# A change to a kernel

A Trainium2 kernel in raw Bass. Each change is traced through the code before it is run; then its result is given, and at the end why.

## The inputs

From the reference program:

~~~python
D_MODEL = 1024
BATCH = 1
SEQ = 256
DEPTH = 2
HEAD_DIM = 64
CHUNK = 64
FOX_HEADS = 4
FOX_BLOCK = 128
GLA_HEADS = 4
GLA_LOWRANK = 16
GLA_TAU = 16.0
RET_HEADS = 4
ROPE_THETA = 10000.0
SSD_HEADS = 8
SSD_GROUPS = 2
SSD_STATE = 64
SSD_CONV = 4
SSD_INNER = SSD_HEADS * HEAD_DIM
SSD_CONV_CH = SSD_INNER + 2 * SSD_GROUPS * SSD_STATE
FOX_W = FOX_HEADS * HEAD_DIM
GLA_W = GLA_HEADS * HEAD_DIM
RET_W = RET_HEADS * HEAD_DIM
N_BRANCH = 4
FFN_HIDDEN = ((8 * D_MODEL + 3 * 256 - 1) // (3 * 256)) * 256
NORM_EPS = 1e-6
IN_SPLITS = (FOX_W, FOX_W, FOX_W, FOX_HEADS,
             GLA_W, GLA_W, GLA_W, GLA_LOWRANK, GLA_W,
             RET_W, RET_W, RET_W, RET_W,
             SSD_INNER, SSD_CONV_CH, SSD_HEADS,
             N_BRANCH * D_MODEL)
N_IN = sum(IN_SPLITS)
N_BRANCHES = 4
BRANCH_WIDTH = D_MODEL // N_BRANCHES
MOBA_HEADS = 4
MOBA_HEAD_DIM = BRANCH_WIDTH // MOBA_HEADS
MOBA_BLOCK = 256
MOBA_TOPK = 3
Q_BLOCK = 128
CONV_WIDTH = 3
DIFF_HEADS = 4
def setup_inputs(seed=0):
    out = dict(first_inputs(seed))
    for name, value in second_inputs(seed + 1).items():
        if name != "x":
            out[name + "_2"] = value
    return out
def setup_inputs(seed=0):
    import zlib
    import numpy as np
    out = dict(_drawn_inputs(seed))
    spreads = {}
    factors = {'fox_qn': 3.825,
     'fox_kn': 5.695,
     'gla_norm': 2.858,
     'ret_norm': 2.851,
     'ssd_conv_b': 3.059,
     'diff_lambda_2': 2.89,
     'ssd_norm': 2.985,
     'diff_subln_g_2': 3.668,
     'pool_scale_2': 2.999,
     'ffn_norm_g_2': 2.861}
    for name, (base, spread) in spreads.items():
        noise = np.random.default_rng([zlib.crc32(name.encode()), seed]).standard_normal(out[name].shape)
        drawn = base * np.exp(spread * noise) if base else spread * noise
        out[name] = jnp.asarray(drawn.astype(out[name].dtype))
    for name, factor in factors.items():
        out[name] = (out[name] * factor).astype(out[name].dtype)
    return out
~~~

## The kernel

This version passes the check below. Parts that the changes do not touch are left out, as marked.

~~~python
import math
from contextlib import ExitStack
import numpy as np
import concourse.bass as bass
from concourse import mybir
F32 = mybir.dt.float32
F32R = mybir.dt.float32r
I32 = mybir.dt.int32
U32 = mybir.dt.uint32
ALU = mybir.AluOpType
ACT = mybir.ActivationFunctionType
AX = mybir.AxisListType.X
P = 128
D = 1024
S = 256
KT = D // P
NT = S // P
L1 = 2
HD = 64
RH = 4
# ... lines 21 to 26 stand in the diff
HI = 3
BIG = 3.0e38
# ... lines 29 to 36 left out
def constants():
    a = np.arange(P)
    j, t = a[:, None], a[None, :]
    parts = [
# ... lines 41 to 49 left out
        ("half", (j // 64 == np.arange(2)[None]) * 1.0),
# ... lines 51 to 56 stand in the diff
    for name, m in parts:
        CST[name] = (at, m.shape[1])
        at += m.shape[1]
    return np.concatenate([m.astype(np.float32) for _, m in parts], 1)
# ... lines 61 to 93 left out
def program(nc, a, out, stop=99):
    ctx = ExitStack()
    with ctx:
# ... lines 97 to 101 left out
        top = [base + (-base) % 64]
        def sb(name, shape, dtype=F32, at=None):
            size = int(np.prod(shape[1:])) * 4
            if at is None:
                at = top[0]
                top[0] += size + (-size) % 32
                assert top[0] <= base + room, (name, top[0] - base, room)
            return nc.alloc_sbuf_tensor_at(name, shape, dtype, offset=at)
        ring_at = top[0]
        raw = sb("raw", [P, RAW, 2048])
        lo = sb("w_lo", [P, RAW, 2048], F32R, at=ring_at)
        hi = sb("w_hi", [P, HI, 2048], F32R)
        xhi = sb("xhi", [P, 10, S], F32R)
        xlo = sb("xlo", [P, 10, S], F32R)
        x = sb("x", [P, NT, D])
        u_at = top[0]
# ... lines 118 to 120 left out
        ghi = sb("ghi", [P, 2, NT, P], F32R, at=u_at)
# ... lines 122 to 127 stand in the diff
        fgain = sb("fgain", [P, D], at=g_at + 16384)
        NC = max(v[0] + v[1] for v in CST.values())
        cst = sb("cst", [P, NC])
        def C(name, lo_=0, n=None):
            at, w = CST[name]
            return cst[:, at + lo_:at + (w if n is None else lo_ + n)]
        cols1 = sb("cols1", [P, L1, 60])
        cols2 = sb("cols2", [P, L1, 25])
# ... lines 136 to 141 left out
        nstat = sb("nstat", [P, 8])
# ... lines 143 to 151 left out
        E = sb("E", [P, 6, 256])
# ... lines 153 to 166 left out
        top[0] = type1_at
        router = sb("router", [P, KT, NE])
        wgrp = sb("wgrp", [64, L1, 4, 64])
        biasT = sb("biasT", [P, 8, S])
# ... lines 171 to 179 stand in the diff
        plT = sb("plT", [64, 4, S], at=u_at + 4 * 2560 + 2048)
        onehot = sb("onehot", [33, 384], at=g_at + 24576)
# ... lines 182 to 193 stand in the diff
        X = [4, 5, 6, 7]
        scratch = nc.dram_tensor("bias_rows", (8, 384), F32, kind="Internal").ap()
        def sem(name):
            return ctx.enter_context(nc.semaphore(name))
        full = [sem(f"bank_full{i}") for i in range(8)]
        free = [sem(f"bank_free{i}") for i in range(8)]
        raw_full = [sem(f"raw_full{i}") for i in range(RAW)]
        hi_ready = sem("hi_ready")
        lo_ready = sem("lo_ready")
        w_used = sem("w_used")
        x_loaded, cst_loaded, par_loaded = sem("x_loaded"), sem("cst_loaded"), sem("par_loaded")
        par2_loaded, rows_out, bias_in, fgain_in, stored = (sem(n) for n in
            ("par2_loaded", "bias_rows_out", "bias_in", "final_gain_in", "stored"))
# ... lines 207 to 213 stand in the diff
                     conv_out=3, conv_exp=3, xbc=3, ssd_c=1, ssd_x=1, cb=1, ssd_p=8, ssd_dx=2, z_exp=1, y_ssd=1,
# ... lines 215 to 217 left out
        T = {name: sem(name) for name in STEPS}
        def at(name, l, n=1):
            return l * STEPS[name] + n
        uses, fulls = [0] * 8, [0] * 8
        USE, FULL, CH, FFB = {}, {}, {}, {}
        def claim(key, *banks, streamed=False):
            for b in banks:
                uses[b] += 1
                USE[key, b] = uses[b]
                if not streamed:
                    fulls[b] += 1
                    FULL[key, b] = fulls[b]
        phases = []
# ... lines 231 to 235 left out
        phases = phases[:2 * stop]
        c = ffb = 0
        XREADY = []
        last_x = None
        for k in phases:
# ... lines 241 to 246 left out
            if k[0] in ("mix1", "mix2"):
# ... lines 248 to 263 left out
                last_x = [(b, USE[(k, "out"), b] + 1) for b in range(4)]
            else:
                J = FFJ[k[0]]
# ... lines 267 to 283 stand in the diff
            return USE[key, b] + 1
        def fl(key, b):
# ... lines 286 to 294 stand in the diff
            dn(0, 0, 4)
            n = (J - 3) // 2
# ... lines 297 to 302 left out
            for j in range(1 + 2 * n, J - 1):
                u0(j + 1, 0, 2 + 3 * j)
# ... lines 305 to 312 stand in the diff
            def slot(c, it=0, eo=0, per=0):
                if c >= RAW:
                    sp.wait_ge(w_used, c - RAW + 1 + 6 * it + per * eo)
                return c % RAW
# ... lines 317 to 332 left out
            def feed_forward(c0, J, wa, wb, wd, eo=0, per=0):
                va, vb = (w.rearrange("(k p) n -> p k n", p=P) for w in (wa, wb))
                def up(j, it, c, k0):
                    s = slot(c0 + c, it, eo, per)
                    dst = raw[:, s, :].rearrange("p (k n) -> p k n", k=4)
                    f = j * FB + it * (2 * FB)
                    sp.dma_start(dst[:, :, 0:FB], va[:, k0:k0 + 4, bass.ds(f, FB)]).then_inc(raw_full[s], 16)
                    sp.dma_start(dst[:, :, FB:2 * FB], vb[:, k0:k0 + 4, bass.ds(f, FB)]).then_inc(raw_full[s], 16)
                def down(j, it, c):
                    s = slot(c0 + c, it, eo, per)
                    for i in range(2):
                        f = j * FB + i * P + it * (2 * FB)
                        sp.dma_start(raw[:, s, 1024 * i:1024 * i + 1024], wd[bass.ds(f, P), :]).then_inc(raw_full[s], 16)
                walk(sp, J, lambda j, it, c: up(j, it, c, 0), lambda j, it: None,
                     lambda j, it, c: up(j, it, c, 4), down)
            for k in phases:
# ... lines 349 to 366 left out
                elif k[0] == "ffn1":
                    feed_forward(c0, FFJ[k[0]], a["w_ffn_in"][l][:, 0:FH1], a["w_ffn_in"][l][:, FH1:2 * FH1], a["w_ffn_out"][l])
                elif k[0] == "ffn2":
# ... lines 370 to 379 stand in the diff
        @block.tensor
        def _(pe):
            mm = nc.tensor.matmul
            ident = C("ident")
            def tr(dst, src):
                return nc.tensor.transpose(dst, src, ident)
            def gemm_half(banks, c, k0, start, stop, it=0, eo=0, per=0):
                s, h = c % RAW, c % HI
                pe.wait_ge(lo_ready, c + 1 + 6 * it + per * eo)
                for k in range(4):
                    for t in range(NT):
                        tok = slice(t * P, t * P + P)
                        wh, wl = (w[:, i, k * 512:k * 512 + 512] for w, i in ((hi, h), (lo, s)))
                        mm(bank[banks[t]][:, :], xhi[:, k0 + k, tok], wh, start=start and k == 0, stop=False)
                        mm(bank[banks[t]][:, :], xlo[:, k0 + k, tok], wh, start=False, stop=False)
                        last = mm(bank[banks[t]][:, :], xhi[:, k0 + k, tok], wl, start=False, stop=stop and k == 3)
                last.then_inc(w_used, 1)
# ... lines 397 to 416 left out
            def norm(k, n):
                pe.wait_ge(norm_h, 2 * n + 2)
                for i in range(4):
                    transposes_to(k, X[i], [hrow[:, t, (2 * i + kk) * P:(2 * i + kk + 1) * P] for kk in range(2) for t in range(NT)])
# ... lines 421 to 634 left out
            def mixer(k):
# ... lines 636 to 692 left out
                for b in range(4):
                    pe.wait_ge(free[b], use((k, "out"), b))
                for i in range(4):
# ... lines 696 to 726 stand in the diff
                if k[0] == "norm":
                    norm(k, n)
# ... lines 729 to 733 left out
                else:
                    b, key = X[0], (k, "router")
                    for i in range(4):
                        pe.wait_ge(free[X[i]], ev(("norm", k[1], "moe"), X[i]))
                    for t in range(NT):
                        for kt in range(KT):
                            for j, xx in enumerate((xhi, xlo)):
# ... lines 741 to 748 stand in the diff
            def link(ins):
                links[0] += 1
                ins.then_inc(act_link, 1)
                act.wait_ge(act_link, links[0])
# ... lines 753 to 759 stand in the diff
                    act.wait_ge(w_used, c - HI + 1 + 6 * it + per * eo)
                go(hi[:, c % HI, :], raw[:, c % RAW, :], ACT.Copy).then_inc(hi_ready, 1)
            def rsqrt(dst, src, n, eps, done):
                link(go(dst, src, ACT.Ln, scale=1.0 / n, bias=eps))
                go(dst, dst, ACT.Exp, scale=-0.5).then_inc(done, 1)
            def norm(k, n, ready):
# ... lines 766 to 773 left out
                for i in range(4):
                    b = X[i]
                    act.wait_ge(full[b], fl(k, b))
                    for j in range(2):
                        kt = 2 * i + j
                        last = go(xhi[:, kt, :], bank[b][:, j * 256:j * 256 + 256], ACT.Copy, scale=gain_col(k, kt))
                    last.then_inc(norm_hi, 1)
# ... lines 781 to 787 stand in the diff
                go(dst[:, P:3 * P], bank[b][:, P:3 * P], ACT.Exp, bias=small[:, 17 + 2 * h:18 + 2 * h],
                   accum_out=small[:, 36 + h:37 + h]).then_inc(free[b], 1)
            def evac(key, b, dst, src, f=ACT.Copy, **kw):
                go(dst, src, f, **kw).then_inc(free[b], 1)
            def gemm_out(k, n):
                first = k[0] == "mix1"
                mixb = 8 if first else 5
                act.wait_ge(w_used, CH[k] + 2 * n + 2)
# ... lines 796 to 802 left out
            def wait_full(key, b):
                act.wait_ge(full[b], fl(key, b))
# ... lines 805 to 947 left out
            def mixer(k):
# ... lines 949 to 957 left out
                for pos in range(2 * nb, 2 * nb + ny):
                    conv(c0 + pos + 2)
                for i in range(4):
# ... lines 961 to 986 stand in the diff
                last = go(rot[:, i], ang[:, i], ACT.Sin)
# ... lines 988 to 994 left out
            for k, ready in zip(phases, XREADY):
# ... lines 996 to 998 left out
                elif k[0] in ("mix1", "mix2"):
                    if k == ("mix2", 0):
                        act.wait_ge(setup2_v, 1)
                        go(lam[:, :, 0:2], lam[:, :, 0:2], ACT.Exp).then_inc(setup_s, 1)
# ... lines 1003 to 1005 left out
                else:
                    act.wait_ge(route_m, 1)
# ... lines 1008 to 1016 stand in the diff
            V = nc.vector
            def link(ins):
                links[0] += 1
# ... lines 1020 to 1026 stand in the diff
                                ALU.subtract).then_inc(lo_ready, 1)
            def lo_tiles(b, hi_sem, hi_val, i, gain):
                dve.wait_ge(hi_sem, hi_val)
                for j in range(2):
                    kt = 2 * i + j
                    src = bank[b][:, j * 256:j * 256 + 256]
# ... lines 1033 to 1036 left out
            def norm(k, n):
                l, f = k[1], k[2]
                dve.wait_ge(norm_rstd, n + 1)
                for t in range(NT):
                    if f is None:
                        if t == 0:
# ... lines 1043 to 1054 stand in the diff
                dve.wait_ge(full[b], fl(key, b))
            def out_of(k, n):
                for t in range(NT):
                    dve.wait_ge(free[gbank(n, t)], ev((k, "gemm", n), gbank(n, t)))
            def maxima(key, b, h, name, l, n):
                wait_full(key, b)
                V.tensor_reduce(small[:, 16 + 2 * h:17 + 2 * h], bank[b][:, 0:P], AX, ALU.max, negate=True)
                V.tensor_reduce(small[:, 17 + 2 * h:18 + 2 * h], bank[b][:, P:3 * P], AX, ALU.max, negate=True).then_inc(T[name], 1)
# ... lines 1063 to 1073 left out
            def two(ap):
                return ap.rearrange("p (t n) -> p t n", t=2)
# ... lines 1076 to 1202 left out
                            last = V.tensor_scalar(kT[:, g, :], E[:, 5, :], C("half", g, 1), None, ALU.mult)
# ... lines 1204 to 1319 left out
            def mixer(k):
# ... lines 1321 to 1332 left out
                for br in range(4):
# ... lines 1334 to 1339 left out
                    for t in range(NT):
                        for n in range(2):
# ... lines 1342 to 1344 left out
                            V.tensor_tensor(dst, bank[b][:, :], gg, ALU.mult).then_inc(free[b], 1)
# ... lines 1346 to 1350 left out
                dve.wait_ge(w_used, c0 + pos)
                for t in range(NT):
                    for n in range(2):
# ... lines 1354 to 1390 stand in the diff
            V.memset(epst[:, 1:2], 1e-5)
# ... lines 1392 to 1422 left out
            for k in phases:
# ... lines 1424 to 1448 left out
                    mixer(k)
# ... lines 1450 to 1479 stand in the diff
            G = nc.gpsimd
            links = [0]
            loads = [0, 0]
            def link(ins):
                links[0] += 1
                ins.then_inc(pool_link, 1)
                pool.wait_ge(pool_link, links[0])
# ... lines 1487 to 1577 left out
            for k, ready in zip(phases, XREADY):
# ... lines 1579 to 1592 left out
                elif k[0] == "mix2":
                    if k[1] == 0:
                        pool.wait_ge(free[X[0]], ev("bias_rows", X[0]))
                        pool.dma_start(scratch, tabT[0:8, :]).then_inc(rows_out, 16)
# ... lines 1597 to 1602 stand in the diff
FFJ = {"ffn1": FH1 // FB, "ffn2": FH1 // FB, "moe": FH2 // FB}
# ... lines 1604 to 1626 left out
~~~

## The check

Each version is built for the chip and then run in the instruction-level simulator with its race detector on. The run must end, and the outputs must be finite and agree with the reference within bounds. A version can fail by a data race, a semaphore race, a deadlock, NaN or inf, wrong values, a read of memory that it has not written, or a refusal by the build. The simulator fills memory that was never written with NaN and refuses most reads of bytes that still belong to an earlier tile. The race detector takes semaphore waits and drains, with what follows from them, as order. Queue order serves between TensorE's matmuls and transposes, except in the row-tile case below; on another engine it does not order a compute instruction's write after an earlier compute instruction's read, whatever the distance. It also counts as data races, when nothing orders them, two engines on one PSUM bank and 32-partition quadrant, reads included; two matmuls from different row tiles of one tiling mode into one bank and quadrant; and two Pool instructions in which different Q7 cores both read or both write the same 16 partitions, the cores being counted from each operand's start partition. A wait on an engine's compute instruction covers its earlier compute instructions. Most reads of SBUF or PSUM bytes last written under another tensor's name are refused, padding included.

## Change 1, to the kernel above

~~~diff
--- before.py
+++ after.py
@@ -21,6 +21,8 @@
 FH1 = 2816
 FH2 = 3584
 NE = 8
+MORE = (2 * S) // (P + 1)
+JOBS = NE + MORE + 1
 FB = 256
 BLK = 512
 RAW = 6
@@ -51,6 +53,8 @@
         ("halfs", (j // 64 == np.arange(2)[None]) * 0.125),
         ("quarter", (j // 32 == np.arange(4)[None]) * 32 ** -0.5),
         ("experts", np.zeros((P, 1)) + np.arange(NE)[None]),
+        ("countdown", np.zeros((P, 1)) + NE - np.arange(NE)[None]),
+        ("slots", np.zeros((P, 1)) + np.arange(P)[None]),
         ("freq", np.zeros((P, 1)) + (np.float32(10000.0) ** (-np.arange(32, dtype=np.float32) / np.float32(32)))[None]),
     ]
     at = 0
@@ -122,6 +126,10 @@
         glo = sb("glo", [P, 2, NT, P], F32R, at=u_at + 2048)
         silu = sb("silu", [P, NT, FB], at=u_at + 4096)
         gprod = sb("gprod", [P, NT, FB], at=u_at + 6144)
+        pick = sb("pick", [P, NT, P], at=u_at + 8192)
+        pick_g = sb("pick_g", [P, NT, P], at=u_at + 9216)
+        pick_t = sb("pick_t", [P, NT, P], at=u_at + 10240)
+        y = sb("y", [P, D], at=u_at + 11264)
         hrow = sb("hrow", [P, NT, D], at=g_at)
         rope_t = sb("rope_t", [P, 3, NT, 8, 32], at=g_at + 8192)
         sq = sb("sq", [P, NT, 512], at=g_at + 16384)
@@ -171,9 +179,11 @@
         poolw = sb("poolw", [P, 4, 384])
         tab = sb("tab", [33, 8])
         tabT = sb("tabT", [8, 384])
+        p2_at = top[0]
         P2m = sb("P2m", [P, 4, 384])
         kT2 = sb("kT2", [P, 2, S])
         qM2 = sb("qM2", [P, 4, 2, S])
+        mgain = sb("mgain", [P, D], at=p2_at)
         type2_end = top[0]
         top[0] = max(type1_end, type2_end)
         ybT = sb("ybT", [P, 2, S], at=u_at + 4 * 2560)
@@ -182,12 +192,20 @@
         ang = sb("ang", [P, 4, NT, 32], at=g_at + 24576)
         posi = sb("posi", [P, NT], I32, at=g_at + 28672)
         posf = sb("posf", [P, NT], at=g_at + 28672 + 64)
-        gate8 = sb("gate8", [P, NT, 8])
-        m8 = sb("m8", [P, NT, 8])
-        i8 = sb("i8", [P, NT, 8], U32)
-        i8f = sb("i8f", [P, NT, 2])
-        lg8 = sb("lg8", [P, NT, 8])
-        top2 = sb("top2", [P, NT, 4])
+        gate8 = sb("gate8", [P, NT, 8], at=u_at + 15360)
+        m8 = sb("m8", [P, NT, 8], at=u_at + 15424)
+        i8 = sb("i8", [P, NT, 8], U32, at=u_at + 15488)
+        i8f = sb("i8f", [P, NT, 2], at=u_at + 15552)
+        lg8 = sb("lg8", [P, NT, 8], at=u_at + 15616)
+        top2 = sb("top2", [P, NT, 4], at=u_at + 15680)
+        chosen = sb("chosen", [P, NT, 8], at=u_at + 15744)
+        rank = sb("rank", [P, 3, 8], at=u_at + 15808)
+        over = sb("over", [P, 4, 8], at=u_at + 15936)
+        prod8 = sb("prod8", [P, NT, 8], at=u_at + 16064)
+        jobpos = sb("jobpos", [P, NT, JOBS], at=u_at + 16128)
+        jobgate = sb("jobgate", [P, NT, JOBS], at=u_at + 16256)
+        jobs_f = sb("jobs_f", [P, 4], at=u_at + 16384)
+        jobs_i = sb("jobs_i", [P, 4], I32, at=u_at + 16448)
         if top[0] > base + room:
             raise ValueError("SBUF")
         bank = [ctx.enter_context(nc.psum_tensor(f"bank{i}", [P, 512], F32)) for i in range(8)]
@@ -207,7 +225,11 @@
         setup_v, setup_s, setup2_v = sem("setup_vector"), sem("setup_scalar"), sem("setup2_vector")
         norm_ss, norm_rstd, norm_h, norm_hi = sem("norm_sumsq"), sem("norm_rstd"), sem("norm_rows"), sem("norm_hi")
         silu_done, ghi_done = sem("silu_done"), sem("gated_hi")
-        route_m, route_e, routed = sem("route_max"), sem("route_exp"), sem("routed")
+        route_m, route_e = sem("route_max"), sem("route_exp")
+        chosen_ready, routed = sem("chosen_ready"), sem("routed")
+        pick_ready = sem("pick_ready")
+        gather_hi = sem("gather_hi")
+        moe_gain_in = sem("moe_gain_in")
         dve_link, act_link, pool_link = sem("vector_link"), sem("scalar_link"), sem("pool_link")
         STEPS = dict(z_abs=1, z_log=1, decay=1, fox_ss=1, fox_rstd=1, fox_qn=1, builds=12, fox_max=4,
                      gla_prod=1, gla_p=4, gate_exp=2, br_ss=3, br_rstd=3, y_gla=1, y_ret=1, rope=1, ret_decay=4,
@@ -267,17 +289,30 @@
                 FFB[k] = ffb
                 if k[0] == "moe":
                     claim((k, "router"), X[0])
-                for e in range(NE if k[0] == "moe" else 1):
+                    claim((k, "rank"), X[1])
+                    claim((k, "gather"), 2, 3)
+                    u0, f0 = list(uses), list(fulls)
+                    for j in range(J):
+                        claim((k, "U", j), j % 2, streamed=True)
+                        if j == 0:
+                            claim((k, "scatter"), X[2], X[3], 2, 3)
+                            claim((k, "turned"), X[2])
+                        if j == J - 1:
+                            claim((k, "next"), 2, 3)
+                        claim((k, "T", j), j % 2)
+                    claim((k, "D"), X[0], X[1], streamed=True)
+                    JU, JF = [m - n for m, n in zip(uses, u0)], [m - n for m, n in zip(fulls, f0)]
+                    c += 2
+                else:
                     for j in range(J):
                         for t in range(NT):
-                            claim((k, e, "U", j), 2 * (j % 2) + t, streamed=True)
-                            claim((k, e, "T", j), 2 * (j % 2) + t)
-                    claim((k, e, "D"), *X, streamed=True)
+                            claim((k, "U", j), 2 * (j % 2) + t, streamed=True)
+                            claim((k, "T", j), 2 * (j % 2) + t)
+                    claim((k, "D"), *X, streamed=True)
                     c += 3 * J
                     ffb += 2 * J
-                last_x = [(b, USE[(k, e, "D"), b] + 1) for b in X]
+                    last_x = [(b, USE[(k, "D"), b] + 1) for b in X]
         END = c
-        MOE0 = CH.get(("moe", 1), END)
         def use(key, b):
             return USE[key, b]
         def ev(key, b):
@@ -286,9 +321,10 @@
             return FULL[key, b]
         def gbank(n, t):
             return 2 * (n % 2) + t
-        def walk(eng, J, u0, tr, u1, dn):
+        def walk(eng, J, u0, tr, u1, dn, early=lambda: None, late=lambda: None):
             u0(0, 0, 0)
             u1(0, 0, 1)
+            early()
             u0(1, 0, 2)
             tr(0, 0)
             u1(1, 0, 3)
@@ -305,8 +341,17 @@
                 tr(j, 0)
                 u1(j + 1, 0, 3 + 3 * j)
                 dn(j, 0, 4 + 3 * j)
+            late()
             tr(J - 1, 0)
             dn(J - 1, 0, 3 * J - 1)
+        def each_job(eng, job):
+            with eng.Fori(0, NE) as e:
+                job(e)
+            nj = eng.value_load(jobs_i[0:1, MORE:MORE + 1], min_val=NE, max_val=NE + MORE)
+            with eng.If(nj > NE):
+                with eng.Fori(NE, nj) as e:
+                    job(e)
+            return nj
         block = ctx.enter_context(nc.Block())
         @block.sync
         def _(sp):
@@ -370,10 +415,20 @@
                     feed_forward(c0, FFJ[k[0]], a["dense_w1_2"][0], a["dense_w3_2"][0], a["dense_w2_2"][0])
                 else:
                     J = FFJ[k[0]]
+                    wts = [a["moe_w1_2"][0], a["moe_w3_2"][0], a["moe_w2_2"][0]]
+                    def job(e, expert):
+                        feed_forward(c0, J, *(w[bass.ds(expert, 1)].rearrange("a k n -> (a k) n") for w in wts), e, 3 * J)
                     with sp.Fori(0, NE) as e:
-                        feed_forward(c0, J, a["moe_w1_2"][0][bass.ds(e, 1)].rearrange("a k n -> (a k) n"),
-                                     a["moe_w3_2"][0][bass.ds(e, 1)].rearrange("a k n -> (a k) n"),
-                                     a["moe_w2_2"][0][bass.ds(e, 1)].rearrange("a k n -> (a k) n"), e, 3 * J)
+                        job(e, e)
+                    sp.wait_ge(routed, 1)
+                    nj = sp.value_load(jobs_i[0:1, MORE:MORE + 1], min_val=NE, max_val=NE + MORE)
+                    with sp.If(nj > NE):
+                        with sp.Fori(NE, nj) as e:
+                            job(e, sp.value_load(jobs_i[0:1, bass.ds(e - NE, 1)], min_val=0, max_val=NE - 1))
+                    for i in range(2):
+                        s = slot(c0 + i, 0, nj, 3 * J)
+                        for h in range(2):
+                            sp.dma_start(raw[:, s, 1024 * h:1024 * h + 1024], wts[2][0, 0:P, :]).then_inc(raw_full[s], 16)
             sp.wait_ge(norm_h, 2 * len([k for k in phases if k[0] == "norm"]) + 2)
             sp.dma_start(out.rearrange("(t p) n -> p t n", p=P), hrow[:, :, :]).then_inc(stored, 16)
             sp.wait_ge(stored, 16)
@@ -696,31 +751,92 @@
                     pe.wait_ge(free[X[i]], ev((k, "mT", i), X[i]))
                     gemm_rows((0, 1, 2, 3), c, xt(2 * i), i == 0, i == 3)
                     c += 1
-            def feed_forward(k, J, eo=0):
-                c0, per = CH[k], 3 * J
+            def feed_forward(k, J):
+                c0 = CH[k]
                 for i in range(4):
                     pe.wait_ge(free[X[i]], ev(("norm", k[1], k[0]), X[i]))
                 def up(j, it, c, half):
                     banks = [gbank(j, t) for t in range(NT)]
                     if half == 0:
                         for b in banks:
-                            pe.wait_ge(free[b], use((k, 0, "U", j), b) + 2 * it + J * eo)
-                    gemm_half(banks, c0 + c, 4 * half, half == 0, half == 1, it, eo, per)
+                            pe.wait_ge(free[b], use((k, "U", j), b) + 2 * it)
+                    gemm_half(banks, c0 + c, 4 * half, half == 0, half == 1, it)
                 def turn(j, it):
                     for t in range(NT):
                         b = gbank(j, t)
-                        pe.wait_ge(free[b], use((k, 0, "T", j), b) + 2 * it + J * eo)
+                        pe.wait_ge(free[b], use((k, "T", j), b) + 2 * it)
                         tr(bank[b][:, 0:P], gprod[:, t, 0:P])
                         tr(bank[b][:, P:2 * P], gprod[:, t, P:2 * P]).then_inc(full[b], 1)
                 def down(j, it, c):
                     if j == 0:
                         for b in X:
-                            pe.wait_ge(free[b], use((k, 0, "D"), b) + eo)
+                            pe.wait_ge(free[b], use((k, "D"), b))
                     for t in range(NT):
                         b = gbank(j, t)
-                        pe.wait_ge(free[b], ev((k, 0, "T", j), b) + 2 * it + J * eo)
-                    gemm_rows(X, c0 + c, lambda kk, t: (ghi[:, kk, t, :], glo[:, kk, t, :]), j == 0, j == J - 1, it, eo, per)
+                        pe.wait_ge(free[b], ev((k, "T", j), b) + 2 * it)
+                    gemm_rows(X, c0 + c, lambda kk, t: (ghi[:, kk, t, :], glo[:, kk, t, :]), j == 0, j == J - 1, it)
                 walk(pe, J, lambda j, it, c: up(j, it, c, 0), turn, lambda j, it, c: up(j, it, c, 1), down)
+            def gather(k, e):
+                pe.wait_ge(pick_ready, e + 1)
+                for i in range(2):
+                    b = 2 + i
+                    pe.wait_ge(free[b], use((k, "gather"), b) + JU[b] * e)
+                    for m in range(4):
+                        for t in range(NT):
+                            last = mm(bank[b][:, m * P:m * P + P], hrow[:, t, (4 * i + m) * P:(4 * i + m + 1) * P],
+                                      pick[:, t, :], start=t == 0, stop=t == NT - 1)
+                    last.then_inc(full[b], 1)
+            def scatter(k, e):
+                for b in (X[0], X[1]):
+                    pe.wait_ge(free[b], use((k, "D"), b) + JU[b] * e)
+                for b, (t, n) in zip((X[2], X[3], 2, 3), ((0, 0), (0, 1), (1, 0), (1, 1))):
+                    pe.wait_ge(free[b], use((k, "scatter"), b) + JU[b] * e)
+                    mm(bank[b][:, :], pick_t[:, t, :], y[:, n * 512:n * 512 + 512], start=True, stop=True).then_inc(full[b], 1)
+            def expert_job(k, J, e):
+                c0, per = CH[k], 3 * J
+                def up(j, it, c, half):
+                    b = j % 2
+                    if half == 0:
+                        pe.wait_ge(free[b], use((k, "U", j), b) + 2 * it + JU[b] * e)
+                    if j == 0:
+                        pe.wait_ge(free[2 + half], ev((k, "gather"), 2 + half) + JU[2 + half] * e)
+                    s, h = (c0 + c) % RAW, (c0 + c) % HI
+                    pe.wait_ge(lo_ready, c0 + c + 1 + 6 * it + per * e)
+                    for m in range(4):
+                        kt, w = 4 * half + m, slice(m * 512, m * 512 + 512)
+                        mm(bank[b][:, :], xhi[:, kt, 0:P], hi[:, h, w], start=kt == 0, stop=False)
+                        mm(bank[b][:, :], xlo[:, kt, 0:P], hi[:, h, w], start=False, stop=False)
+                        last = mm(bank[b][:, :], xhi[:, kt, 0:P], lo[:, s, w], start=False, stop=kt == KT - 1)
+                    last.then_inc(w_used, 1)
+                def early():
+                    scatter(k, e)
+                    b = X[2]
+                    pe.wait_ge(free[b], use((k, "turned"), b) + JU[b] * e)
+                    for t in range(NT):
+                        last = tr(bank[b][:, t * P:t * P + P], pick_g[:, t, :])
+                    last.then_inc(full[b], 1)
+                def turn(j, it):
+                    b = j % 2
+                    pe.wait_ge(free[b], use((k, "T", j), b) + 2 * it + JU[b] * e)
+                    tr(bank[b][:, 0:P], gprod[:, 0, 0:P])
+                    tr(bank[b][:, P:2 * P], gprod[:, 0, P:2 * P]).then_inc(full[b], 1)
+                def down(j, it, c):
+                    if j == 0:
+                        for b in (X[0], X[1]):
+                            pe.wait_ge(free[b], use((k, "D"), b) + JU[b] * e)
+                    pe.wait_ge(free[j % 2], ev((k, "T", j), j % 2) + 2 * it + JU[j % 2] * e)
+                    s, h = (c0 + c) % RAW, (c0 + c) % HI
+                    pe.wait_ge(lo_ready, c0 + c + 1 + 6 * it + per * e)
+                    for m in range(2):
+                        for n in range(2):
+                            o, first, final = bank[X[n]][:, :], j == 0 and m == 0, j == J - 1 and m == 1
+                            w = slice(m * 1024 + n * 512, m * 1024 + n * 512 + 512)
+                            mm(o, ghi[:, m, 0, :], hi[:, h, w], start=first, stop=False)
+                            mm(o, glo[:, m, 0, :], hi[:, h, w], start=False, stop=False)
+                            last = mm(o, ghi[:, m, 0, :], lo[:, s, w], start=False, stop=final)
+                    last.then_inc(w_used, 1)
+                walk(pe, J, lambda j, it, c: up(j, it, c, 0), turn, lambda j, it, c: up(j, it, c, 1), down,
+                     early, lambda: gather(k, e + 1))
             pe.wait_ge(cst_loaded, 16)
             n = 0
             for k in phases:
@@ -741,8 +857,18 @@
                                 last = mm(bank[b][:, t * 8:t * 8 + 8], xx[:, kt, t * P:t * P + P].bitcast(F32), router[:, kt, :],
                                           start=kt == 0 and j == 0, stop=kt == KT - 1 and j == 1)
                     last.then_inc(full[b], 1)
-                    with pe.Fori(0, NE) as e:
-                        feed_forward(k, FFJ["moe"], e)
+                    b = X[1]
+                    pe.wait_ge(free[b], use((k, "rank"), b))
+                    pe.wait_ge(chosen_ready, 1)
+                    mm(bank[b][:, 0:8], C("triu"), chosen[:, 0, :], start=True, stop=True)
+                    for o, m in ((8, "triu"), (16, "ones")):
+                        mm(bank[b][:, o:o + 8], C("ones"), chosen[:, 0, :], start=True, stop=False)
+                        last = mm(bank[b][:, o:o + 8], C(m), chosen[:, 1, :], start=False, stop=True)
+                    last.then_inc(full[b], 1)
+                    gather(k, 0)
+                    pe.wait_ge(routed, 1)
+                    nj = each_job(pe, lambda e: expert_job(k, FFJ["moe"], e))
+                    scatter(k, nj)
         @block.scalar
         def _(act):
             links = [0]
@@ -753,7 +879,7 @@
             def go(dst, src, f, **kw):
                 return nc.scalar.activation(dst, src, f, **kw)
             def conv(c, it=0, eo=0, per=0):
-                if c >= END or (c >= MOE0 and not per):
+                if c >= END and not per:
                     return
                 act.wait_ge(raw_full[c % RAW], 32 * (c // RAW + 1) + 32 * it + 32 * (per // RAW) * eo)
                 if c >= HI:
@@ -781,7 +907,7 @@
             def gain_col(k, kt):
                 l, f = k[1], k[2]
                 return cols1[:, l, kt:kt + 1] if f == "mix1" else cols1[:, l, 8 + kt:9 + kt] if f == "ffn1" \
-                    else cols2[:, l, kt:kt + 1] if f == "mix2" else cols2[:, l, 8 + kt:9 + kt]
+                    else cols2[:, l, kt:kt + 1] if f == "mix2" else cols2[:, l, 8 + kt:9 + kt] if f == "ffn2" else 1.0
             def softmax_exp(key, b, h, dst, max_sem, max_val):
                 act.wait_ge(max_sem, max_val)
                 go(dst[:, 0:P], bank[b][:, 0:P], ACT.Exp, bias=small[:, 16 + 2 * h:17 + 2 * h], accum_out=small[:, 32 + h:33 + h])
@@ -961,26 +1087,39 @@
                     hi_tiles(k, "mT", i, "m_hi" if first else "m_hi_b", l, None)
                 for pos in range(2 * nb + ny, 2 * nb + ny + 4):
                     conv(c0 + pos + 2)
-            def feed_forward(k, J, eo=0):
-                c0, per, f0 = CH[k], 3 * J, FFB[k]
+            def feed_forward(k, J):
+                c0 = CH[k]
                 def up_done(j, it, c):
-                    conv_in_expert(c, it)
+                    conv(c0 + c + 2, it)
+                    for t in range(NT):
+                        act.wait_ge(w_used, c0 + c + 1 + 6 * it)
+                        go(silu[:, t, :], bank[gbank(j, t)][:, 0:FB], ACT.Silu).then_inc(silu_done, 1)
+                def turn(j, it):
                     for t in range(NT):
                         b = gbank(j, t)
-                        act.wait_ge(w_used, c0 + c + 1 + 6 * it + per * eo)
-                        go(silu[:, t, :], bank[b][:, 0:FB], ACT.Silu).then_inc(silu_done, 1)
-                def conv_in_expert(c, it):
-                    if k[0] != "moe" or c + 2 < per:
-                        conv(c0 + c + 2, it, eo, per)
+                        act.wait_ge(full[b], fl((k, "T", j), b) + it)
+                        go(ghi[:, :, t, :], bank[b][:, 0:FB].rearrange("p (a b) -> p a b", a=2), ACT.Copy).then_inc(ghi_done, 1)
+                walk(act, J, lambda j, it, c: conv(c0 + c + 2, it), turn, up_done, lambda j, it, c: conv(c0 + c + 2, it))
+            def gathered(k, e):
+                for i in range(2):
+                    b = 2 + i
+                    act.wait_ge(full[b], fl((k, "gather"), b) + JF[b] * e)
+                    go(xhi[:, 4 * i:4 * i + 4, 0:P], bank[b][:, :].rearrange("p (m n) -> p m n", m=4), ACT.Copy).then_inc(gather_hi, 1)
+            def expert_job(k, J, e):
+                c0, per = CH[k], 3 * J
+                def up_done(j, it, c):
+                    conv(c0 + c + 2, it, e, per)
+                    act.wait_ge(w_used, c0 + c + 1 + 6 * it + per * e)
+                    go(silu[:, 0, :], bank[j % 2][:, 0:FB], ACT.Silu).then_inc(silu_done, 1)
                 def turn(j, it):
-                    for t in range(NT):
-                        b = gbank(j, t)
-                        act.wait_ge(full[b], fl((k, 0, "T", j), b) + it + (J // 2) * eo)
-                        go(ghi[:, :, t, :], bank[b][:, 0:FB].rearrange("p (a b) -> p a b", a=2), ACT.Copy).then_inc(ghi_done, 1)
-                if k[0] == "moe":
-                    conv(c0, 0, eo, per)
-                    conv(c0 + 1, 0, eo, per)
-                walk(act, J, lambda j, it, c: conv_in_expert(c, it), turn, up_done, lambda j, it, c: conv_in_expert(c, it))
+                    b = j % 2
+                    act.wait_ge(full[b], fl((k, "T", j), b) + it + JF[b] * e)
+                    go(ghi[:, :, 0, :], bank[b][:, 0:FB].rearrange("p (a b) -> p a b", a=2), ACT.Copy).then_inc(ghi_done, 1)
+                walk(act, J, lambda j, it, c: conv(c0 + c + 2, it, e, per), turn, up_done,
+                     lambda j, it, c: conv(c0 + c + 2, it, e, per), late=lambda: gathered(k, e + 1))
+                act.wait_ge(w_used, c0 + per + per * e)
+                for n in range(2):
+                    go(y[:, n * 512:n * 512 + 512], bank[X[n]][:, :], ACT.Copy).then_inc(free[X[n]], 1)
             eps1, eps2 = epst[:, 0:1], epst[:, 1:2]
             act.wait_ge(setup_v, 1)
             for i in range(2):
@@ -1008,9 +1147,12 @@
                     for t in range(NT):
                         last = go(top2[:, t, 0:1], m8[:, t, 1:2], ACT.Exp, bias=top2[:, t, 1:2])
                     last.then_inc(route_e, 1)
-                    with act.Fori(0, NE) as e:
-                        feed_forward(k, FFJ["moe"], e)
-            norm(("norm", 0, None), n, last_x)
+                    gathered(k, 0)
+                    act.wait_ge(routed, 1)
+                    nj = each_job(act, lambda e: expert_job(k, FFJ["moe"], e))
+                    for b in (X[2], X[3], 2, 3):
+                        act.wait_ge(free[b], ev((k, "scatter"), b) + JU[b] * nj)
+            norm(("norm", 0, None), n, None if phases[-1][0] == "moe" else last_x)
         @block.vector
         def _(dve):
             links = [0]
@@ -1020,7 +1162,7 @@
                 ins.then_inc(dve_link, 1)
                 dve.wait_ge(dve_link, links[0])
             def conv(c, it=0, eo=0, per=0):
-                if c >= END or (c >= MOE0 and not per):
+                if c >= END and not per:
                     return
                 dve.wait_ge(hi_ready, c + 1 + 6 * it + per * eo)
                 V.tensor_tensor(lo[:, c % RAW, :], raw[:, c % RAW, :], hi[:, c % HI, :].bitcast(F32),
@@ -1043,12 +1185,18 @@
                             dve.wait_ge(fgain_in, 16)
                         V.scalar_tensor_tensor(out=hrow[:, t, :], in0=x[:, t, :], scalar=nstat[:, 4 + t:5 + t], in1=fgain[:, :],
                                                op0=ALU.mult, op1=ALU.mult).then_inc(norm_h, 1)
+                    elif f == "moe":
+                        if t == 0:
+                            dve.wait_ge(moe_gain_in, 16)
+                        V.scalar_tensor_tensor(out=hrow[:, t, :], in0=x[:, t, :], scalar=nstat[:, 4 + t:5 + t], in1=mgain[:, :],
+                                               op0=ALU.mult, op1=ALU.mult).then_inc(norm_h, 1)
                     else:
                         V.tensor_scalar(hrow[:, t, :], x[:, t, :], nstat[:, 4 + t:5 + t], None, ALU.mult).then_inc(norm_h, 1)
                 if f is None:
                     return
                 col = (lambda kt: cols1[:, l, kt:kt + 1]) if f == "mix1" else (lambda kt: cols1[:, l, 8 + kt:9 + kt]) if f == "ffn1" \
-                    else (lambda kt: cols2[:, l, kt:kt + 1]) if f == "mix2" else (lambda kt: cols2[:, l, 8 + kt:9 + kt])
+                    else (lambda kt: cols2[:, l, kt:kt + 1]) if f == "mix2" else (lambda kt: cols2[:, l, 8 + kt:9 + kt]) \
+                    if f == "ffn2" else (lambda kt: 1.0)
                 for i in range(4):
                     lo_tiles(X[i], norm_hi, 4 * n + i + 1, i, col)
             def wait_full(key, b):
@@ -1354,37 +1502,121 @@
                         b = 2 * t + n
                         xx = x[:, t, n * 512:n * 512 + 512]
                         V.tensor_tensor(xx, bank[b][:, :], xx, ALU.add).then_inc(free[b], 1)
-            def feed_forward(k, J, eo=0):
-                c0, per, f0 = CH[k], 3 * J, FFB[k]
-                def cv(c, it):
-                    if k[0] != "moe" or c + 2 < per:
-                        conv(c0 + c + 2, it, eo, per)
+            def feed_forward(k, J):
+                c0, f0 = CH[k], FFB[k]
                 def up_done(j, it, c):
-                    cv(c, it)
+                    conv(c0 + c + 2, it)
                     for t in range(NT):
                         b = gbank(j, t)
-                        dve.wait_ge(silu_done, f0 + 2 * j + t + 1 + 4 * it + 2 * J * eo)
+                        dve.wait_ge(silu_done, f0 + 2 * j + t + 1 + 4 * it)
                         V.tensor_tensor(gprod[:, t, :], bank[b][:, FB:2 * FB], silu[:, t, :], ALU.mult).then_inc(free[b], 1)
                 def turn(j, it):
                     for t in range(NT):
                         b = gbank(j, t)
-                        dve.wait_ge(ghi_done, f0 + 2 * j + t + 1 + 4 * it + 2 * J * eo)
+                        dve.wait_ge(ghi_done, f0 + 2 * j + t + 1 + 4 * it)
                         V.tensor_tensor(glo[:, :, t, :], bank[b][:, 0:FB].rearrange("p (a b) -> p a b", a=2),
                                         ghi[:, :, t, :].bitcast(F32), ALU.subtract).then_inc(free[b], 1)
-                if k[0] == "moe":
-                    conv(c0, 0, eo, per)
-                    conv(c0 + 1, 0, eo, per)
-                walk(dve, J, lambda j, it, c: cv(c, it), turn, up_done, lambda j, it, c: cv(c, it))
-                dve.wait_ge(w_used, c0 + per + per * eo)
+                walk(dve, J, lambda j, it, c: conv(c0 + c + 2, it), turn, up_done, lambda j, it, c: conv(c0 + c + 2, it))
+                dve.wait_ge(w_used, c0 + 3 * J)
                 for t in range(NT):
                     for n in range(2):
                         b = X[2 * t + n]
                         xx = x[:, t, n * 512:n * 512 + 512]
-                        if k[0] == "moe":
-                            V.scalar_tensor_tensor(out=xx, in0=bank[b][:, :], scalar=gate8[:, t, bass.ds(eo, 1)], in1=xx,
-                                                   op0=ALU.mult, op1=ALU.add).then_inc(free[b], 1)
-                        else:
-                            V.tensor_tensor(xx, bank[b][:, :], xx, ALU.add).then_inc(free[b], 1)
+                        V.tensor_tensor(xx, bank[b][:, :], xx, ALU.add).then_inc(free[b], 1)
+            def pick_tokens(e):
+                for t in range(NT):
+                    where = jobpos[:, t, bass.ds(e, 1)]
+                    V.tensor_scalar(pick[:, t, :], C("slots"), where, None, ALU.is_equal)
+                    last = V.tensor_scalar(pick_g[:, t, :], C("slots"), where, jobgate[:, t, bass.ds(e, 1)], ALU.is_equal, ALU.mult)
+                last.then_inc(pick_ready, 1)
+            def gathered(k, e):
+                for i in range(2):
+                    b, rows = 2 + i, slice(4 * i, 4 * i + 4)
+                    dve.wait_ge(gather_hi, 2 * e + i + 1)
+                    V.tensor_tensor(xlo[:, rows, 0:P], bank[b][:, :].rearrange("p (m n) -> p m n", m=4),
+                                    xhi[:, rows, 0:P].bitcast(F32), ALU.subtract).then_inc(free[b], 1)
+            def scattered(k, e):
+                for b, (t, n) in zip((X[2], X[3], 2, 3), ((0, 0), (0, 1), (1, 0), (1, 1))):
+                    xx = x[:, t, n * 512:n * 512 + 512]
+                    dve.wait_ge(full[b], fl((k, "scatter"), b) + JF[b] * e)
+                    V.tensor_tensor(xx, bank[b][:, :], xx, ALU.add).then_inc(free[b], 1)
+            def expert_job(k, J, e):
+                c0, per, f0 = CH[k], 3 * J, FFB[k]
+                def up_done(j, it, c):
+                    conv(c0 + c + 2, it, e, per)
+                    dve.wait_ge(silu_done, f0 + j + 1 + 2 * it + J * e)
+                    V.tensor_tensor(gprod[:, 0, :], bank[j % 2][:, FB:2 * FB], silu[:, 0, :], ALU.mult).then_inc(free[j % 2], 1)
+                def turn(j, it):
+                    dve.wait_ge(ghi_done, f0 + j + 1 + 2 * it + J * e)
+                    V.tensor_tensor(glo[:, :, 0, :], bank[j % 2][:, 0:FB].rearrange("p (a b) -> p a b", a=2),
+                                    ghi[:, :, 0, :].bitcast(F32), ALU.subtract).then_inc(free[j % 2], 1)
+                def early():
+                    scattered(k, e)
+                    b = X[2]
+                    dve.wait_ge(full[b], fl((k, "turned"), b) + JF[b] * e)
+                    V.tensor_copy(pick_t[:, :, :].rearrange("p t n -> p (t n)"), bank[b][:, 0:NT * P]).then_inc(free[b], 1)
+                    pick_tokens(e + 1)
+                walk(dve, J, lambda j, it, c: conv(c0 + c + 2, it, e, per), turn, up_done,
+                     lambda j, it, c: conv(c0 + c + 2, it, e, per), early, lambda: gathered(k, e + 1))
+            def route(k):
+                b, key = X[0], (k, "router")
+                V.memset(pick_t[:, :, :], 0.0)
+                V.memset(y[:, :], 0.0)
+                V.memset(jobpos[:, :, :], -1.0)
+                V.memset(jobgate[:, :, :], 0.0)
+                wait_full(key, b)
+                V.tensor_copy(lg8[:, :, :], two(bank[b][:, 0:16])).then_inc(free[b], 1)
+                dve.wait_ge(free[b], ev(key, b))
+                for t in range(NT):
+                    last = V.max(m8[:, t, :], lg8[:, t, :])
+                link(last)
+                for t in range(NT):
+                    V.max_index(i8[:, t, :], m8[:, t, :], lg8[:, t, :])
+                    last = V.tensor_scalar(top2[:, t, 1:2], m8[:, t, 0:1], -1.0, None, ALU.mult)
+                last.then_inc(route_m, 1)
+                dve.wait_ge(route_m, 1)
+                link(V.tensor_copy(i8f[:, :, :], i8[:, :, 0:2]))
+                for t in range(NT):
+                    last = V.tensor_scalar(chosen[:, t, :], C("experts"), i8f[:, t, 0:1], None, ALU.is_equal)
+                link(last)
+                for t in range(NT):
+                    last = V.scalar_tensor_tensor(out=chosen[:, t, :], in0=C("experts"), scalar=i8f[:, t, 1:2], in1=chosen[:, t, :],
+                                                  op0=ALU.is_equal, op1=ALU.add)
+                last.then_inc(chosen_ready, 1)
+                dve.wait_ge(route_e, 1)
+                link(V.tensor_scalar_add(top2[:, :, 2:3], top2[:, :, 0:1], 1.0))
+                link(V.reciprocal(top2[:, :, 2:3], top2[:, :, 2:3]))
+                link(V.tensor_tensor(top2[:, :, 3:4], top2[:, :, 2:3], top2[:, :, 0:1], ALU.mult))
+                for t in range(NT):
+                    V.tensor_scalar(gate8[:, t, :], C("experts"), i8f[:, t, 0:1], top2[:, t, 2:3], ALU.is_equal, ALU.mult)
+                    last = V.tensor_scalar(lg8[:, t, :], C("experts"), i8f[:, t, 1:2], top2[:, t, 3:4], ALU.is_equal, ALU.mult)
+                link(last)
+                V.tensor_tensor(jobgate[:, :, 0:NE], gate8[:, :, :], lg8[:, :, :], ALU.add)
+                b, key = X[1], (k, "rank")
+                wait_full(key, b)
+                V.tensor_copy(rank[:, :, :].rearrange("p t n -> p (t n)"), bank[b][:, 0:24]).then_inc(free[b], 1)
+                dve.wait_ge(free[b], ev(key, b))
+                link(V.scalar_tensor_tensor(out=rank[:, 0:NT, :], in0=chosen[:, :, :], scalar=1e6, in1=rank[:, 0:NT, :],
+                                            op0=ALU.mult, op1=ALU.add))
+                link(V.tensor_scalar(jobpos[:, :, 0:NE], rank[:, 0:NT, :], 1000001.0, None, ALU.subtract))
+                pick_tokens(0)
+                link(V.tensor_scalar(over[:, 0, :], rank[:, 2, :], float(P), None, ALU.is_gt))
+                V.tensor_reduce(jobs_f[:, MORE:MORE + 1], over[:, 0, :], AX, ALU.add)
+                link(V.tensor_tensor(over[:, 1, :], over[:, 0, :], C("countdown"), ALU.mult))
+                link(V.max(over[:, 2, :], over[:, 1, :]))
+                for i in range(MORE):
+                    link(V.tensor_scalar(over[:, 3, :], over[:, 1, :], over[:, 2, i:i + 1], None, ALU.is_equal))
+                    for src, dst in ((jobpos, jobpos), (jobgate, jobgate)):
+                        for t in range(NT):
+                            last = V.tensor_tensor(prod8[:, t, :], src[:, t, 0:NE], over[:, 3, :], ALU.mult)
+                        link(last)
+                        link(V.tensor_reduce(dst[:, :, NE + i:NE + i + 1], prod8[:, :, :], AX, ALU.add))
+                V.tensor_scalar(jobpos[:, :, NE:NE + MORE], jobpos[:, :, NE:NE + MORE], float(P), None, ALU.subtract)
+                link(V.tensor_scalar(jobs_f[:, 0:MORE], over[:, 2, 0:MORE], -1.0, float(NE), ALU.mult, ALU.add))
+                link(V.tensor_scalar(jobs_f[:, 0:MORE], jobs_f[:, 0:MORE], float(NE - 1), None, ALU.min))
+                link(V.tensor_scalar_add(jobs_f[:, MORE:MORE + 1], jobs_f[:, MORE:MORE + 1], float(NE)))
+                V.tensor_copy(jobs_i[:, :], jobs_f[:, :]).then_inc(routed, 1)
+                dve.wait_ge(routed, 1)
             for b in range(8):
                 V.memset(small[:, 56 + b:57 + b], 0.0).then_inc(free[b], 1)
             V.memset(epst[:, 0:1], 1e-6)
@@ -1450,30 +1682,10 @@
                 elif k[0] != "moe":
                     feed_forward(k, FFJ[k[0]])
                 else:
-                    b, key = X[0], (k, "router")
-                    wait_full(key, b)
-                    V.tensor_copy(lg8[:, :, :], bank[b][:, 0:16].rearrange("p (t n) -> p t n", t=2)).then_inc(free[b], 1)
-                    dve.wait_ge(free[b], ev(key, b))
-                    for t in range(NT):
-                        last = V.max(m8[:, t, :], lg8[:, t, :])
-                    link(last)
-                    for t in range(NT):
-                        V.max_index(i8[:, t, :], m8[:, t, :], lg8[:, t, :])
-                        last = V.tensor_scalar(top2[:, t, 1:2], m8[:, t, 0:1], -1.0, None, ALU.mult)
-                    last.then_inc(route_m, 1)
-                    dve.wait_ge(route_m, 1)
-                    link(V.tensor_copy(i8f[:, :, :], i8[:, :, 0:2]))
-                    dve.wait_ge(route_e, 1)
-                    link(V.tensor_scalar_add(top2[:, :, 2:3], top2[:, :, 0:1], 1.0))
-                    link(V.reciprocal(top2[:, :, 2:3], top2[:, :, 2:3]))
-                    link(V.tensor_tensor(top2[:, :, 3:4], top2[:, :, 2:3], top2[:, :, 0:1], ALU.mult))
-                    for t in range(NT):
-                        V.tensor_scalar(gate8[:, t, :], C("experts"), i8f[:, t, 0:1], top2[:, t, 2:3], ALU.is_equal, ALU.mult)
-                        last = V.tensor_scalar(lg8[:, t, :], C("experts"), i8f[:, t, 1:2], top2[:, t, 3:4], ALU.is_equal, ALU.mult)
-                    link(last)
-                    link(V.tensor_tensor(gate8[:, :, :], gate8[:, :, :], lg8[:, :, :], ALU.add))
-                    with dve.Fori(0, NE) as e:
-                        feed_forward(k, FFJ["moe"], e)
+                    route(k)
+                    gathered(k, 0)
+                    nj = each_job(dve, lambda e: expert_job(k, FFJ["moe"], e))
+                    scattered(k, nj)
             norm(("norm", 0, None), n)
         @block.gpsimd
         def _(pool):
@@ -1597,6 +1809,9 @@
                         pool.wait_ge(rows_out, 16)
                         pool.dma_start(biasT[:, :, :], bass.AP(scratch.tensor, 0, [[1, P], [384, 8], [1, S]])).then_inc(bias_in, 16)
                     merge(k)
+                    if k[1] == L1 - 1 and ("moe", k[1]) in phases:
+                        pool.wait_ge(full[X[2]], fl((k, "dy1"), X[2]))
+                        pool.dma_start(mgain[:, :], a["ffn_norm_g_2"][k[1]].partition_broadcast(P)).then_inc(moe_gain_in, 16)
             for b, v in last_x:
                 pool.wait_ge(free[b], v)
             pool.dma_start(fgain[:, :], a["final_norm_g_2"].partition_broadcast(P)).then_inc(fgain_in, 16)
~~~

### Trace

1. Hunks in order.
- Constants: MORE = 512 // 129 = 3, JOBS = 12; tables "countdown" and "slots".
- SBUF: pick, pick_g, pick_t, y and the small routing tensors in the u region; mgain over P2m.
- Semaphores: chosen_ready, pick_ready, gather_hi, moe_gain_in.
- Claims: rank, gather, and per job U, scatter, turned, next, T, D; JU and JF; MOE0 removed.
- Walk gains early/late; each_job adds a runtime loop. SP adds extra experts and two trailing chunk loads.
- PE gathers, runs a job and scatters; ACT and DVE evacuate and route; the final norm gets ready None; Pool loads mgain.

2. Space and overlap. From u_at: pick 8192–9216, pick_g to 10240, pick_t to 11264, y to 15360. Then gate8 15360, m8 15424, i8 15488, i8f 15552, lg8 15616, top2 15680, chosen 15744, rank 15808–15904, over 15936–16064, prod8 to 16128, jobpos 16128–16224, jobgate 16256–16352, jobs_f 16384, jobs_i 16448–16464. No pair overlaps. The u region's declaration is left out; plT already reaches u_at+16384. The constant table grows by 136 floats, 544 bytes, while about 320 bytes of small tensors leave the top. Growth is small and the total cannot be formed.

3. Are the per-job counts right? J = 14. JU: banks 0 and 1 get 14 each, banks 2 and 3 get 2, banks 4 and 5 get 1, bank 6 gets 2, bank 7 gets 1. Actual frees per job: gprod and glo give 2 per j, seven j per bank, 14; scattered plus gathered give 2 on banks 2 and 3; y evacuation gives 1 on 4 and 5; scattered plus turned copy give 2 on bank 6. All match. JF is 7, 7, 2, 2, 0, 0, 2, 1, matching the full increments.

4. Gather on bank 2, with g = use(gather). Gather 0 needs g. Scatter 0 has use g+1. Gather 1, in job 0's late(), needs g+2, reached after gathered(0) and scattered(0). Scatter 1 needs g+3. After the last job scatter(nj) needs g+1+2nj, which gathered(nj) supplies. ACT's full wait for gather 1 is f+2, and scatter 0 was f+1. Consistent.

5. Chunk numbering. per = 42, divisible by RAW 6 and HI 3, and raw_full grows by 32·7 a job. With MOE0 gone, who converts chunks c0 and c0+1? The moe branch sets c += 2, so END = c0+2 and the preceding mixer's conv(c0+pos+2) reaches both. Inside job e, c = 40 and 41 convert positions 42 and 43, which are job e+1's 0 and 1. After the last job SP loads two chunks at slot(c0+i, 0, nj, 42), so those converts have data. ACT's conv of 43 needs w_used through chunk 40, which PE reaches without it. No cycle.

6. Can the walk's tail lock? PE: dn(12,40), gather(e+1), tr(13), dn(13,41). Gather needs pick_ready ≥ e+2, posted in DVE early() of job e. ACT and DVE follow the same order, then ACT copies y after w_used reaches c0+42+42e. PE's next scatter waits free[4] and free[5] at use(D)+e+1, which those copies post. No cycle appears.

7. Overwrites. xhi for job e+1 is written after full of the gather, issued after u1(13). The Trainium skill's TensorE page states that MATMULs start and complete in program order, so earlier xhi reads are done. xlo follows gather_hi. silu(j+1) follows w_used of u1(j+1), issued after tr(j), which waited for gprod(j). ghi(j) follows full of T(j), after dn(j-1). y is overwritten after w_used of the whole job, past the scatter reading it.

8. pick_t: the scatter reads it, then "turned" is transposed into bank 6, then DVE copies after its full. The next scatter first waits free[6] at use(scatter)+2(e+1), including that copy. pick and pick_g are rewritten only after full of "turned", later than both PE reads. Job 0 scatters zeros from zeroed y and pick_t; PE has waited on routed, which covers the memsets.

9. Same-engine order in route. The Trainium skill's VectorE page warns that the DRAIN does not protect a read after write. gate8 and lg8 are linked before the sum. jobgate is unlinked, but the later wait on free[b] after the rank copy covers it. The first pick is after a linked jobpos. jobs_f[3] from the reduce is covered by the next link, over and prod8 are linked in every trip, and jobs_i follows a link. chosen is handed to PE by chosen_ready.

10. Values. Triangular counts give rank r; 1e6 + r is exact in fp32, so chosen position is r−1 and unchosen is about −1e6. Positions 128 to 255 miss all slots and go to an overflow job after subtracting 128. At most three experts exceed 128 among 512 assignments. countdown 8..1 gives expert 8−value; value 0 clips to 7 and is not run. Column 11, used by pick_tokens(11), was memset. Unused gathered slots are zero, hence y is zero.

11. PSUM flags in rank: the group at columns 0:8 closes before the starts at 8:16 and 16:24. The PSUM page says first_mm clears bits, not data, so finished columns survive. All evacuations wait full before touching a bank, and silu then gprod are ordered by silu_done.

12. Final hand-over. last_x remains mix2's output banks 0–3, so Pool loads fgain during moe. g_at+16384 is shared with sq; no moe line uses sq, and mixer users precede the output. ACT's final norm waits all four scatter frees at JU·nj, so x and the hrow reads are complete. How norm treats None is left out; the first norm also receives None.

13. mgain is 4096 bytes inside P2m's 6144. Pool waits full[6] for "dy1", after which PE's earlier reads are complete. Whether another P2m reader follows is in omitted mixer lines. moe_gain_in ≥ 16 guards the read. Gain 1.0 then prevents a double gain in both xhi and xlo.

14. Operands: f32 gather and scatter outputs are 128 or 512 columns inside one bank. Runtime indices stay below 12, and jobs_i is read by each engine after routed. GpSimd touches no PSUM. The forecast is a pass; the riskiest new access is the mgain write over P2m, closed on the printed lines by `pool.wait_ge(full[X[2]], fl((k, "dy1"), X[2]))`. Residual risk sits in hidden P2m users, the builder's runtime loop and the space total.

Verdict before the run: it passes the check (chance of passing: 75 in 100).

### Result

The version passed the check.

## Why change 1 passed

A near version read memory that it had not written, or went out of bounds:

~~~text
RuntimeError: Attempt to read data for sbuf tensor raw_49 (id: 7) accessed memory that's potentially conflicting with
  - w_lo_50 (line 113, 
~~~

From that version to this one:

~~~diff
--- before.py
+++ after.py
@@ -429,5 +429,5 @@
                         s = slot(c0 + i, 0, nj, 3 * J)
                         for h in range(2):
-                            sp.dma_start(raw[0:1, s, 8 * h:8 * h + 8], a["ones8"]).then_inc(raw_full[s], 16)
+                            sp.dma_start(raw[:, s, 1024 * h:1024 * h + 1024], wts[2][0, 0:P, :]).then_inc(raw_full[s], 16)
             sp.wait_ge(norm_h, 2 * len([k for k in phases if k[0] == "norm"]) + 2)
             sp.dma_start(out.rearrange("(t p) n -> p t n", p=P), hrow[:, :, :]).then_inc(stored, 16)
~~~

The easiest place to break is the end of the last job. Both `walk` calls convert two chunks ahead through `conv(c0 + c + 2, it, e, per)`, so c = 40 and 41 convert positions 42 and 43. After the last job no expert uses those positions, yet ACT still runs `go(hi[:, c % HI, :], raw[:, c % RAW, :], ACT.Copy)` over 128 partitions and 2048 columns. DVE reads the same `raw` slot in its subtraction.

`lo` (named w_lo) lies at `ring_at`, on the bytes of `raw`, and each conversion leaves the slot written under w_lo. The check's rule refuses bytes last written under another tensor's name.

The passing SP code closes this with two loads of `raw[:, s, 1024 * h:1024 * h + 1024]`, which rewrite the whole slot as raw. The near version wrote only `raw[0:1, s, 8 * h:8 * h + 8]`, 16 columns of one partition. Both forms raise raw_full by 32, so the waits passed either way. The message names raw against w_lo; the reader is likely ACT's copy, the first to read the slot. No matmul uses the two converted chunks, so only the read itself was refused; on a chip, not run, they would be unused data.

The trace in hindsight. Step 5 decided it: it found that positions 42 and 43 are converted after the last job and that SP loads two trailing chunks. Its words "so those converts have data" never compare the loaded bytes with the full-slot read, nor name the w_lo alias, which is what the near run broke. One sentence of step 11 is false: "All evacuations wait full before touching a bank". `expert_job` on ACT waits `w_used` before the `silu` read and before the copies into `y`, and DVE's `gprod` waits `silu_done`; those banks are claimed with `streamed=True`, and `w_used`, raised by the last matmul of the chunk, gives the order instead. Steps 2, 12 and 13 rested on left-out lines: the space total and the u region, the users of `sq` and how `norm` treats None, and later readers of P2m. The pass settles that the build had space and that the checker found no conflict on those accesses in this run. The riskiest access named, mgain over P2m, was not the one the near version exposed.

To carry over. Where a pipeline converts chunks ahead and a loop's last trip converts chunks nobody uses, check that the filler loads write every byte the conversion reads, under the name it reads, and not only that the semaphore count is right.
